# A change to a kernel

A Trainium2 kernel in raw Bass. Each change is traced through the code before it is run; then its result is given, and at the end why.

## The inputs

From the reference program:

~~~python
D_MODEL = 2048
BATCH = 1
SEQ = 256
DEPTH = 1
D_MIX = D_MODEL
HEAD_DIM = 128
ATT_HEADS = (D_MIX // 2) // HEAD_DIM
D_ATT = ATT_HEADS * HEAD_DIM
D_RNN = D_MIX - D_ATT
RNN_BLOCKS = 8
RNN_BLOCK = D_RNN // RNN_BLOCKS
CONV_WIDTH = 4
LRU_C = 8.0
Q_BLOCK = 128
COL_Q = 0
COL_K = COL_Q + D_ATT
COL_V = COL_K + D_ATT
COL_F = COL_V + D_ATT
COL_RX = COL_F + ATT_HEADS
COL_RG = COL_RX + D_RNN
D_IN_PROJ = COL_RG + D_RNN
N_GROUPS = 4
EXPERTS_PER_GROUP = 8
N_EXPERTS = N_GROUPS * EXPERTS_PER_GROUP
TOP_K_INNER = 2
D_EXPERT = D_MODEL // 8
D_PLE = 256
FORGET_BIAS_INIT = 2.0
EPS = 1e-6
N_HEADS_DIFF = 6
N_HEADS_MOBA = 4
N_HEADS_DIL = 6
N_SELF_HEADS = N_HEADS_DIFF + N_HEADS_MOBA + N_HEADS_DIL
W_DIFF = N_HEADS_DIFF * HEAD_DIM
W_MOBA = N_HEADS_MOBA * HEAD_DIM
W_DIL = N_HEADS_DIL * HEAD_DIM
MIX_WIDTH = W_DIFF + W_MOBA + W_DIL
DIFF_QK_DIM = HEAD_DIM // 2
MOBA_BLOCK = 256
MOBA_TOPK = 3
MOBA_Q_CHUNK = 64
DIL_PAIRS = ((128, 1), (512, 4), (2048, 16))
N_MEM = 256
def setup_inputs(seed=0):
    out = dict(first_inputs(seed))
    for name, value in second_inputs(seed + 1).items():
        if name != "x":
            out[name + "_2"] = value
    return out
def setup_inputs(seed=0):
    import zlib
    import numpy as np
    out = dict(_drawn_inputs(seed))
    spreads = {}
    factors = {'mix_norm': 3.053,
     'q_norm': 5.334,
     'k_norm': 5.74,
     'b_rec_gate': 8.0,
     'b_in_gate': 8.0,
     'ple_norm': 8.0,
     'g_mix_2': 3.879,
     'diff_lambda_2': 5.557,
     'diff_subln_2': 6.719,
     'g_cross_2': 8.0,
     'g_mem_2': 8.0,
     'g_ffn_2': 4.649,
     'conv_b_2': 31.081,
     'g_final_2': 7.756}
    for name, (base, spread) in spreads.items():
        noise = np.random.default_rng([zlib.crc32(name.encode()), seed]).standard_normal(out[name].shape)
        drawn = base * np.exp(spread * noise) if base else spread * noise
        out[name] = __import__('jax').numpy.asarray(drawn.astype(out[name].dtype))
    for name, factor in factors.items():
        out[name] = (out[name] * factor).astype(out[name].dtype)
    return out
~~~

## The kernel

This version passes the check below. Parts that the changes do not touch are left out, as marked.

~~~python
import math
from contextlib import ExitStack
import numpy as np
import concourse.bass as bass
from concourse import mybir
F32 = mybir.dt.float32
F32R = mybir.dt.float32r
BF16 = mybir.dt.bfloat16
I32 = mybir.dt.int32
ALU = mybir.AluOpType
ACT = mybir.ActivationFunctionType
AX_X = mybir.AxisListType.X
P = 128
# ... lines 14 to 17 left out
HEADS1 = 8
# ... lines 19 to 24 left out
N_SELF = N_DIFF + N_MOBA + N_DIL
# ... lines 26 to 63 left out
NORM2 = 8
# ... lines 65 to 73 left out
class Count:
    def __init__(self):
        self.n, self.i, self.per, self.end = 0, None, 0, 0
# ... lines 77 to 81 left out
    def at(self, k=0, div=1, mul=1):
        v = (self.n + k) // div * mul
        if self.i is None:
            return v
        assert self.per % div == 0
        turn = self.per // div * mul
        return self.i * turn + (v - self.start * turn)
def program(nc, I, out):
    ctx = ExitStack()
    with ctx:
        def sb(name, shape, dt=F32):
            return ctx.enter_context(nc.sbuf_tensor(name, shape, dt))
        def sem(name):
            return ctx.enter_context(nc.semaphore(name))
        h = sb("h", [P, TT, D])
        vec = sb("vec", [P, N_VEC])
        ident = sb("ident", [P, P])
        mean = sb("mean", [P, P])
        eps = sb("eps", [P, 1])
        warm = sb("warm", [P, 1])
        lam = sb("lam", [P, 8])
        gain_q = sb("gain_q", [P, KT])
        ss = sb("ss", [P, TT])
        ss_parts = sb("ss_parts", [P, 2, TT])
        rms = sb("rms", [P, TT])
        rstd2 = sb("rstd2", [P, 2, TT])
# ... lines 108 to 114 stand in the diff
        size = (nc.sbuf_usable_end - base) // 32 * 32 - 64
        def at(name, kb, shape, dt=F32):
            off = int(kb * 1024)
            assert off + (2 if dt == BF16 else 4) * int(np.prod(shape[1:])) <= size, (name, off, shape, size)
            return nc.alloc_sbuf_tensor_at(name, shape, dt, offset=base + off)
        raw = at("raw", 0, [P, RING, CHUNK])
        wlo = at("wlo", 0, [P, RING, CHUNK], F32R)
        whi = at("whi", 32, [P, RING, CHUNK], F32R)
        mw = at("mw", 0, [P, 2 * RING, CHUNK])
        xhl = at("xhl", 64, [P, 2, KT, S], F32R)
        xh, xl = xhl[:, 0, :, :], xhl[:, 1, :, :]
        xg = at("xg", 64, [P, 2, KT, 2 * P])
        xT = at("xT", 64, [P, KT, S])
        junk_f = at("junk_f", 66, [P, TT, 1536])
# ... lines 129 to 135 left out
        qk1 = at("qk1", 0, [P, 16, S])
        sq1 = at("sq1", 16, [P, 16, S])
        v1 = at("v1", 16, [P, TT, 1024])
        rxp = at("rxp", 32, [P, RNN_T, 4 + S])
        a_t = at("a_t", 32, [P, RNN_T, S])
        rxc = at("rxc", 41, [P, RNN_T, S])
        gel = at("gel", 49, [P, RNN_T, S])
        r_t = at("r_t", 57, [P, RNN_T, S])
        i_t = at("i_t", 65, [P, RNN_T, S])
        w_rec = at("w_rec", 73, [P, RNN_T, P])
        w_ing = at("w_ing", 77, [P, RNN_T, P])
        negsel = at("negsel", 81, [P, HEADS1, P])
        causal = at("causal", 85, [P, S])
        c_cum = at("c_cum", 86, [P, S])
# ... lines 150 to 159 stand in the diff
        den = at("den", 76, [P, 2, 512])
        z_f = at("z_f", 69, [8, S])
        z_n = at("z_n", 70, [8, S])
        z_y = at("z_y", 71, [8, S])
        z_z = at("z_z", 72, [8, S])
        z_q = at("z_q", 57, [8, S])
        z_s = at("z_s", 58, [8, S])
        z_1 = at("z_1", 59, [8, S])
        t1 = [at("sneg1", 57, [P, 2, 512]), at("e1", 61, [P, 2, 512]), at("pt1", 65, [P, 2, 512])]
        rt_raw = at("rt_raw", 73, [P, KT * N_ROUTER + 92])
        rt_hi = at("rt_hi", 76, [P, KT * N_ROUTER + 92], F32R)
        rt_lo = at("rt_lo", 79, [P, KT * N_ROUTER + 92], F32R)
        lgT = at("lgT", 16, [P, S])
        lg = at("lg", 17, [P, TT, N_ROUTER])
# ... lines 174 to 221 left out
        bias = at("bias", 48, [P, N_SELF, S])
# ... lines 223 to 251 left out
        ps = [ctx.enter_context(nc.psum_tensor(f"ps{b}", [P, 512], F32)) for b in range(2)]
        wide_banks = dict(score=[acc[b][:, k * 512:(k + 1) * 512] for b in range(2) for k in range(2)], probs=tp, outs=ps)
        beside_blocks = dict(score=ps, probs=tp[0:1], outs=tp[1:2])
# ... lines 255 to 277 left out
        sq_ready, ms_mm, ms_root, qk_ready = sem("sq_ready"), sem("ms_mm"), sem("ms_root"), sem("qk_ready")
        inv_ready, inv_hi, inv_lo, inv_mm = (sem(n) for n in ("inv_ready", "inv_hi", "inv_lo", "inv_mm"))
# ... lines 280 to 456 left out
        def _(pool):
# ... lines 458 to 471 left out
            pool.dma_start(negsel[:, :, :], I["negsel"]).then_inc(late_in, 16)
# ... lines 473 to 478 left out
            pool.wait_ge(o_lo, HEADS1)
# ... lines 480 to 491 left out
            pool.dma_start(bias[:, :, :], diagonals).then_inc(b_in, 16)
            pool.wait_ge(o_mm, HEADS1 + 1)
# ... lines 494 to 501 left out
        M1 = HEADS1
# ... lines 503 to 516 left out
        AT = [dict(units=HEADS1, comps=[1] * HEADS1, causal=True, m0=0, u0=0, t=t1, held=2, **beside_blocks),
              dict(units=N_SELF, comps=comps2, causal=True, m0=M1, u0=HEADS1, t=t2, held=2, **beside_blocks),
              dict(units=N_MEM_HEADS, comps=[1] * N_MEM_HEADS, causal=False, m0=M1 + M2, u0=HEADS1 + N_SELF, t=t3, held=4,
                   score=[acc[1 - V_BANK][:, 0:512], acc[1 - V_BANK][:, 512:1024], ps[0], ps[1]], probs=tp, outs=ps)]
# ... lines 521 to 536 left out
        last_sum = [tp[0][:, :], tp[1][:, :], ps[0][:, :], ps[1][:, :], acc[1][:, 0:512], acc[1][:, 512:1024], ps[0][:, :], ps[1][:, :]]
        slots_tp = [tp[0], tp[1], ps[1]]
# ... lines 539 to 544 left out
        def _(pe):
# ... lines 546 to 548 left out
            def three(o, wh, wl, ah_, al_, first, last, weights_stationary):
# ... lines 550 to 552 left out
                for j, (w, a) in enumerate(pairs):
                    lhsT, rhs = (w, a) if weights_stationary else (a, w)
                    mm = pe.matmul(o, lhsT, rhs, start=first and j == 0, stop=last and j == 2, skip_group_check=True)
# ... lines 556 to 567 left out
            def both_terms(out, wh, wl, ahl, k, first, last, tiles):
                for ct in range(tiles):
                    pe.matmul(out(ct).rearrange("p (m n) -> p m n", m=2), wh[:, ct * P:ct * P + P], ahl[:, :, k, :], start=first,
                              stop=False, skip_group_check=True)
                for ct in range(tiles):
                    mm = pe.matmul(out(ct)[:, S:2 * S], wl[:, ct * P:ct * P + P], ahl[:, 0, k, :], start=False, stop=last,
                                   skip_group_check=True)
# ... lines 575 to 643 left out
            def spread_rows():
                pe.wait_ge(n_diag, spreads.n + 1)
                for t in range(TT):
                    mm = pe.matmul(ps[1][:, t * P:t * P + P], mean[:, :], diag[:, t, :], start=True, stop=True,
                                   skip_group_check=True)
                mm.then_inc(n_spread, 1)
                spreads.n += 1
            def run_in(count):
                for _ in range(count):
                    pe.matmul(ps[0][:, 0:P], mean[:, :], mean[:, :], start=True, stop=True, skip_group_check=True)
# ... lines 654 to 683 left out
            def scored(a, s, operands, scores_extra=None):
                A = AT[a]
                for c in range(A["comps"][s]):
# ... lines 687 to 692 left out
                    for t, (c0, c1, _) in enumerate(spans(A)):
                        w = c1 - c0
                        mm = pe.matmul(o[:, c0:c1], q[:, t * P:t * P + P], k[:, 0:w], start=True,
                                       stop=scores_extra is None, skip_group_check=True)
# ... lines 697 to 709 left out
            def valued(a, u, v):
# ... lines 711 to 717 left out
                if A["causal"]:
                    pe.matmul(o[:, 0:S], v(0), pt[:, 0:S], start=True, stop=False, skip_group_check=True)
                    mm = pe.matmul(o[:, P:S], v(1), pt[:, S:S + P], start=False, stop=True, skip_group_check=True)
                else:
                    pe.matmul(o[:, 0:S], v(0), pt[:, 0:S], start=True, stop=False, skip_group_check=True)
                    mm = pe.matmul(o[:, 0:S], v(1), pt[:, S:2 * S], start=False, stop=True, skip_group_check=True)
# ... lines 724 to 742 left out
            pe.matmul(ps[0][0:N_SELF, 0:384], tab[:, :], onehot[:, :], start=True, stop=True).then_inc(b_mm, 1)
# ... lines 744 to 748 left out
            for t in range(RNN_T):
                if t >= 2:
                    pe.wait_ge(gate_read, t - 1)
                pe.matmul(ps[t % 2][:, 0:S], w_rec[:, t, :], rxc[:, t, :], start=True, stop=True, skip_group_check=True)
                pe.matmul(ps[t % 2][:, S:2 * S], w_ing[:, t, :], rxc[:, t, :], start=True, stop=True,
                          skip_group_check=True).then_inc(gate_mm, 1)
            with pe.Fori(1, 4) as j:
                n.enter(j, 8, 1)
                bl.enter(j, 2, 1)
                features(xhl)
                n.leave(3)
                bl.leave(3)
            pe.wait_ge(f_split, 1)
            for k in range(KT):
                mm = three(tp[0][:, 0:S], f_hi[:, k * 8:k * 8 + P], f_lo[:, k * 8:k * 8 + P], xh[:, k, :], xl[:, k, :],
# ... lines 764 to 787 stand in the diff
                if c < 6:
                    qk_spread(c + 2)
            tokens(current, before=means)
            tokens(current, before=spreads_on)
            pe.wait_ge(c_ready, 1)
            pe.wait_ge(late_in, 48)
            def minus_c(u, o, w):
                return pe.matmul(o, negsel[:, u, :], c_cum[:, 0:w], start=False, stop=True, skip_group_check=True)
            rg_out, rg = [], Count()
            def rg_blocks(s, half):
                for _ in range(FILL1[s] - 1 if half else 1):
                    c = rg.n % 4
                    if c == 0:
                        rg_out.append(take())
                    feature_chunk(rg_out[-1], xhl, c)
                    rg.n += 1
            pe.wait_ge(qk_ready, 8)
            attend(0, lambda u, c: (qk1[:, u, :], qk1[:, HEADS1 + u, :]),
                   lambda u: lambda kt: v1[:, kt, u * P:u * P + P], minus_c, rg_blocks)
            def mix1(k):
                if k < HEADS1:
                    return o1[:, 0, k, :], o1[:, 1, k, :]
                return rnn_h[:, k - HEADS1, :], rnn_l[:, k - HEADS1, :]
            def mix1_ready(c):
                if c < HEADS1 // 2:
# ... lines 813 to 826 left out
            for k in range(KT):
# ... lines 828 to 830 left out
                mm = three(ps[0][:, 0:S], rt_hi[:, w], rt_lo[:, w], xh[:, k, :], xl[:, k, :], k == 0, k == KT - 1, True)
            mm.then_inc(rt_mm, 1)
            pe.wait_ge(rt_copy, 1)
            for t in range(TT):
                mm = pe.transpose(ps[1][:, t * P:t * P + P], lgT[:, t * P:t * P + P], ident[:, :])
# ... lines 836 to 842 left out
            pe.matmul(ps[0][:, 0:32], tri_b[:, :], taken[:, 0, :], start=True, stop=True, skip_group_check=True)
            pe.matmul(ps[0][:, 32:64], ones_b[:, :], taken[:, 0, :], start=True, stop=False, skip_group_check=True)
            pe.matmul(ps[0][:, 32:64], tri_b[:, :], taken[:, 1, :], start=False, stop=True, skip_group_check=True)
            pe.matmul(ps[0][:, 64:96], ones_b[:, :], taken[:, 0, :], start=True, stop=False, skip_group_check=True)
            pe.matmul(ps[0][:, 64:96], ones_b[:, :], taken[:, 1, :], start=False, stop=True,
                      skip_group_check=True).then_inc(rank_mm, 1)
# ... lines 849 to 858 left out
            def gather(q, k):
# ... lines 860 to 862 left out
                for j in range(2):
                    for m in range(2 * TT):
                        mm = pe.matmul(o[:, j * 2 * P:(j + 1) * 2 * P], x_k[m // TT][:, m % TT, 2 * k + j, :], g_quad[:, q % 2, m % TT, :],
                                       start=m == 0, stop=m == 2 * TT - 1, skip_group_check=True)
# ... lines 867 to 869 left out
            def scatter(g, k):
# ... lines 871 to 874 left out
                pe.matmul(o[:, :], GT[:, g % 2, q], yh[:, cs], start=True, stop=False, skip_group_check=True)
                pe.matmul(o[:, :], GT[:, g % 2, q], yl[:, cs], start=False, stop=True, skip_group_check=True).then_inc(t_done, 1)
            def transpose(g):
# ... lines 878 to 882 left out
                for t in range(TT):
                    mm = pe.matmul(o[:, S + t * P:S + (t + 1) * P], G[:, t, pair_cols(g)], ident_b[:, :], start=True,
                                   stop=True, skip_group_check=True)
                mm.then_inc(t_done, 1)
            def weights():
                o = use()
                for g in range(PAIRS):
                    for m in range(3 * TT):
                        mm = pe.matmul(o[:, 2 * g:2 * g + 2], G[:, m % TT, pair_cols(g)], c3[:, m // TT, m % TT, 2 * g:2 * g + 2],
                                       start=m == 0, stop=m == 3 * TT - 1, skip_group_check=True)
                mm.then_inc(t_done, 1)
            def gate_up(g, c):
# ... lines 895 to 902 left out
                for k in range(8):
                    for e in range(2):
                        r = slice(64 * e, 64 * e + 64)
                        x_e = xg[:, g // 2 % 2, c % 2 * 8 + k, g % 2 * P + 64 * e:g % 2 * P + 64 * e + 64]
                        mm = pe.matmul(ps[0][r, c // 2 * 256:c // 2 * 256 + 256], x_e,
                                       mw[:, s0 + 2 * e + k // 4, k % 4 * 256:(k % 4 + 1) * 256], start=c % 2 == 0 and k == 0,
                                       stop=c % 2 == 1 and k == 7, skip_group_check=True)
                mm.then_inc(w_used, 1)
            def down(g, j):
# ... lines 912 to 921 left out
                for c in range(2):
                    for b in range(2):
                        for e in range(2):
                            r = slice(64 * e, 64 * e + 64)
                            n5 = slice(b * 512, b * 512 + 512)
                            mm = pe.matmul(acc[c][r, n5], hid_t[:, j, r], mw[:, s0 + 2 * e + c, n5], start=j == 0, stop=j == 1,
                                           skip_group_check=True)
# ... lines 929 to 959 left out
            with pe.If(count > 0):
                pe.wait_ge(y_ready, 2 * PAIRS + 2)
                after_steps(pe)
                for k in range(KT // 2):
                    if k >= 2:
                        pe.wait_ge(ov_act, k - 1)
                    for j in range(2):
                        for t in range(TT):
                            pe.matmul(tp[k % 2][:, j * S + t * P:j * S + (t + 1) * P], x_hi[:, t, 2 * k + j, :], ident_r[:, :],
                                      start=True, stop=False, skip_group_check=True)
                            mm = pe.matmul(tp[k % 2][:, j * S + t * P:j * S + (t + 1) * P], x_lo[:, t, 2 * k + j, :], ident_r[:, :],
                                           start=False, stop=True, skip_group_check=True)
                    mm.then_inc(ov_pe, 1)
                pe.wait_ge(ov_act, KT // 2)
                with pe.Fori(0, count) as i:
                    for m in range(2):
                        pe.wait_ge(ov_in, i * 48 + (16 * m + 16))
                        for ht in range(2):
                            for k in range(KT):
                                mm = pe.matmul(ps[m][:, ht * S:(ht + 1) * S], ov_w[:, k, ht * P:(ht + 1) * P], xT[:, k, :],
                                               start=k == 0, stop=k == KT - 1, skip_group_check=True)
# ... lines 981 to 985 left out
                    for k in range(8):
                        if k >= 2:
                            pe.wait_ge(ov_dve, i * OV_DVE + k)
                        for m in range(2):
                            mm = pe.matmul(acc[0][:, k % 2 * 512:k % 2 * 512 + 512],
                                           hid_o[:, m * S + k % 2 * P:m * S + k % 2 * P + P],
                                           w2[:, m * D + k // 2 * 512:m * D + k // 2 * 512 + 512], start=m == 0, stop=m == 1,
                                           skip_group_check=True)
# ... lines 994 to 996 left out
            def last_scatter(k):
# ... lines 998 to 1002 left out
                pe.matmul(last_sum[k], GT[:, (PAIRS - 1) % 2, q], yh[:, cs], start=True, stop=False, skip_group_check=True)
                pe.matmul(last_sum[k], GT[:, (PAIRS - 1) % 2, q], yl[:, cs], start=False, stop=True,
                          skip_group_check=True).then_inc(last_done, 1)
# ... lines 1006 to 1027 left out
            def mixed_chunk(c):
# ... lines 1029 to 1032 left out
                else:
                    pe.wait_ge(o_lo, HEADS1 + 2 * c + 2)
# ... lines 1035 to 1040 left out
                        continue
                    b = bl.n - at2 - 1
                    if b < 0 or i == END2[b]:
                        out_2[:] = [take()]
                        b += 1
                    c = i - (END2[b - 1] if b else 0)
                    if BLOCKS2[b][0] == QK:
                        feature_chunk(out_2[0], xhl, c)
                    else:
                        token_chunk(out_2[0], current, c)
                    if n.n - n2 == END2[-1]:
                        out_2.clear()
            def projected(s, half):
                for blocks, u in ((SCORES2, s), (VALUES2, s - 2)):
                    if half == (blocks is VALUES2) and u in blocks:
# ... lines 1056 to 1062 stand in the diff
                    m = M1 + N_DIFF + s
                    pe.wait_ge(o_sq, 2 * g + 2)
                    pe.wait_ge(s_max, m)
                    pe.matmul(ps[(m + 1) % 2][:, :], mean[:, :], qk2[:, N_DIFF + 2 * g:N_DIFF + 2 * g + 2, :].rearrange("p a b -> p (a b)"),
                              start=True, stop=True, skip_group_check=True).then_inc(ms_mm, 1)
                projections(FILL2[s] // 2 if half else (FILL2[s] + 1) // 2)
            projections(FIRST2)
            attend(1, operands2, lambda u: lambda kt: v2[:, kt, V_TILE[u] * P:V_TILE[u] * P + P], None, beside_heads, projected)
            for c in (6, 7):
                mixed_chunk(c)
            pe.wait_ge(mem_in, 32)
            tokens(mixed, before=beside(mem, lambda g: None))
            tokens(mixed)
            def mem_rows(c):
                if c == 6:
# ... lines 1078 to 1109 left out
            tokens(heads3, 2, lambda c: pe.wait_ge(o_lo, HEADS1 + N_SELF + 2 * c + 2))
# ... lines 1111 to 1132 left out
        def _(act):
# ... lines 1134 to 1138 left out
            def split(k):
# ... lines 1140 to 1145 left out
                act.activation(whi[:, m % RING, :], raw[:, m % RING, :], ACT.Copy).then_inc(hi_ready, 1)
# ... lines 1147 to 1150 left out
            def own(ins):
                ins.then_inc(act_step, 1)
                steps.n += 1
# ... lines 1154 to 1156 left out
            def norm_rows(src, junk):
# ... lines 1158 to 1162 left out
                act.activation(rms[:, :], ss[:, :], ACT.Sqrt, bias=eps[:, 0:1], scale=1.0 / D).then_inc(n_rms, 1)
            def early_rows(junk):
                act.activation(junk, h[:, 0, 0:1536], ACT.Square, accum_out=ss_parts[:, 0, 0:1]).then_inc(n_early, 1)
            def late_rows(junk):
# ... lines 1167 to 1170 left out
                act.activation(rms[:, :], ss[:, :], ACT.Sqrt, bias=eps[:, 0:1], scale=1.0 / D).then_inc(n_rms, 1)
            def norm_part(hi, g):
                k = norms.n
                act.wait_ge(n_tp, 8 * k + g + 1)
                for j in range(2):
                    kt = 2 * g + j
                    o = act.activation(hi[:, kt, :], tp[g % 2][:, j * S:(j + 1) * S], ACT.Copy,
# ... lines 1178 to 1192 left out
            def exps(a, s):
                A = AT[a]
                sneg, e, _ = A["t"]
                for c in range(A["comps"][s]):
# ... lines 1197 to 1201 left out
                    for t, (c0, c1, _) in enumerate(spans(A)):
                        o = act.activation(dst[:, c0:c1], sneg[:, m % 2, c0:c1], ACT.Exp,
                                           bias=stat[:, m % 2, t:t + 1], scale=-1.0,
                                           accum_out=stat[:, m % 2, 2 + t:3 + t])
                    o.then_inc(s_exp, 1)
            def copied(a, u):
# ... lines 1208 to 1213 left out
                act.activation(pt[:, u % A["held"], 0:w], bank(A, "probs", u)[:, 0:w], ACT.Copy).then_inc(pt_copy, 1)
# ... lines 1215 to 1227 left out
            act.activation(warm[:, :], eps[:, :], ACT.Copy)
# ... lines 1229 to 1234 left out
                    split(g // 2 + 1)
                elif g == 7:
                    consume(1)
            norm_parts(xh, first_splits)
            consume(3)
            for i in range(4):
                act.wait_ge(x_in[i], 32)
            norm_rows(h, hs[:, 0, :])
            consume(4)
            consume(8)
            bl.n += 4
            act.wait_ge(lam_y, 1)
            act.activation(lru_t[:, 1, :], lru_t[:, 0, :], ACT.Exp, scale=-1.0).then_inc(lam_e, 1)
            act.wait_ge(lam_dot, 2)
# ... lines 1249 to 1255 stand in the diff
                act.activation(r_t[:, t, :], ps[t % 2][:, 0:S], ACT.Sigmoid, bias=col(V_BREC + t))
                act.activation(i_t[:, t, :], ps[t % 2][:, S:2 * S], ACT.Sigmoid, bias=col(V_BIN + t)).then_inc(gate_read, 1)
            def decay(b):
                two_t = slice(2 * b, 2 * b + 2)
                act.wait_ge(la_ready, b + 1)
                act.activation(a_t[:, two_t, :], r_t[:, two_t, :], ACT.Exp, scale=-1.0)
                act.activation(r_t[:, two_t, :], r_t[:, two_t, :], ACT.Tanh).then_inc(a_ready, 1)
            def root(b):
                two_t = slice(2 * b, 2 * b + 2)
                act.wait_ge(lru_q, b + 1)
                act.activation(r_t[:, two_t, :], r_t[:, two_t, :], ACT.Sqrt).then_inc(lru_root, 1)
            def squares(b):
                for c in range(2):
                    act.wait_ge(acc_free[bl.n % 2], bl.n // 2 + 1)
                    bl.n += 1
                act.activation(sq1[:, 4 * b:4 * b + 4, :], qk1[:, 4 * b:4 * b + 4, :], ACT.Square).then_inc(sq_ready, 1)
# ... lines 1272 to 1275 left out
            consume(4)
            root(0)
            decay(1)
            consume(4)
            squares(1)
            root(1)
            consume(4)
            decay(2)
            consume(4)
            squares(2)
            root(2)
            decay(3)
            consume(4)
            root(3)
            squares(3)
# ... lines 1291 to 1301 stand in the diff
                act.wait_ge(o_mm, u + 1)
                act.activation(o1[:, 0, u, :], bank(AT[0], "outs", u)[:, 0:S], ACT.Copy).then_inc(o_hi, 1)
            def gelu(tiles, blocks):
                for _ in range(blocks):
                    act.wait_ge(acc_free[bl.n % 2], bl.n // 2 + 1)
                    bl.n += 1
                act.activation(gel[:, tiles, :], gel[:, tiles, :], ACT.Gelu_apprx_tanh).then_inc(gel_ready, 1)
            def rg_blocks(s, half):
                consume(FILL1[s] - 1 if half else 1)
                if half and s == HEADS1:
                    gelu(slice(0, 6), 3)
            attend(0, out1, rg_blocks)
            act.wait_ge(rnn_ready, 1)
            act.activation(rnn_h[:, 0:6, :], gel[:, 0:6, :], ACT.Copy).then_inc(rnn_hi, 1)
            gelu(slice(6, 8), 1)
            act.wait_ge(rnn_ready, 2)
            act.activation(rnn_h[:, 6:8, :], gel[:, 6:8, :], ACT.Copy).then_inc(rnn_hi, 1)
# ... lines 1319 to 1321 left out
            act.activation(rt_hi[:, :], rt_raw[:, :], ACT.Copy).then_inc(rt_e, 1)
            consume(8)
            act.wait_ge(p_in, 16)
            act.activation(pT_h[:, :, :], pT[:, :, :], ACT.Copy).then_inc(rt_e, 1)
# ... lines 1326 to 1331 left out
            act.activation(warm[:, :], eps[:, :], ACT.Sqrt)
# ... lines 1333 to 1339 left out
            act.activation(lgT[:, :], ps[0][:, 0:S], ACT.Copy).then_inc(rt_copy, 1)
            def embedded(b):
                act.wait_ge(chunk_used, n.n + 1)
                act.activation(upb[:, :, b * 512:(b + 1) * 512], acc[bl.n % 2][:, :].rearrange("p (t n) -> p t n", t=TT),
                               ACT.Copy).then_inc(acc_free[bl.n % 2], 1)
# ... lines 1345 to 1347 left out
            for t in range(TT):
                act.activation(x_hi[:, t, :, :], h[:, t, :].rearrange("p (q k) -> p k q", k=KT), ACT.Copy,
# ... lines 1350 to 1358 left out
            def quad_slots(q):
                act.activation(g_quad[:, q % 2, :, :], G[:, :, q * 2 * P:(q + 1) * 2 * P], ACT.Copy).then_inc(quad_ready, 1)
            def gathered(q, k):
                act.wait_ge(t_done, tu.n + 1)
                b = tu.n % 3
                for j in range(2):
                    o = act.activation(xg[:, q % 2, 2 * k + j, :], slots_tp[b][:, j * 2 * P:(j + 1) * 2 * P], ACT.Copy,
# ... lines 1366 to 1368 left out
            def evict(g):
                act.wait_ge(w_ready, 1)
                act.wait_ge(w_used, STEPS * (g + 1))
                for b in range(2):
                    act.activation(yh[:, b * 1024:(b + 1) * 1024], acc[b][:, :], ACT.Copy,
                                   scale=w_slot[:, g:g + 1]).then_inc(y_hi, 1)
            def transposed(g):
                b = tu.n % 3
                act.wait_ge(t_done, tu.n + 1)
                act.activation(hid_t[:, :, :].rearrange("p a b -> p (a b)"), slots_tp[b][:, 0:S], ACT.Copy).then_inc(hid_lo, 1)
                act.activation(GT[:, g % 2, :], slots_tp[b][:, S:2 * S], ACT.Copy).then_inc(t_read[b], 1)
# ... lines 1380 to 1393 left out
            for g in range(PAIRS):
# ... lines 1395 to 1401 left out
                act.activation(sg[:, g % 2, :], ps[0][:, 0:256], ACT.Silu).then_inc(silu_ready, 1)
# ... lines 1403 to 1409 left out
            def evict_last():
                for k in range(4):
# ... lines 1412 to 1415 left out
                    act.activation(yh[:, k * 512:(k + 1) * 512], acc[k // 2][:, k % 2 * 512:k % 2 * 512 + 512], ACT.Copy,
# ... lines 1417 to 1423 left out
            with act.If(count > 0):
                after_steps(act)
                for k in range(KT // 2):
                    act.wait_ge(ov_pe, k + 1)
                    for j in range(2):
                        o = act.activation(xT[:, 2 * k + j, :], tp[k % 2][:, j * S:(j + 1) * S], ACT.Copy,
                                           scale=gain_q[:, 2 * k + j:2 * k + j + 1])
                    o.then_inc(ov_act, 1)
                with act.Fori(0, count) as i:
                    act.wait_ge(ov_pe, i * OV_PE + (OV_X + 1))
                    act.activation(sg.rearrange("p a b -> p (a b)"), ps[0][:, :], ACT.Silu).then_inc(ov_act, 1)
# ... lines 1435 to 1458 left out
            norms.n += 1
            h_done()
            norm_rows(h, hs[:, 0, :])
            consume(6)
            bl.n += 20
            def out2(u):
                q, k = tiles2(u)
                act.wait_ge(o_mm, HEADS1 + u + 1)
                if u < N_DIFF:
                    act.wait_ge(o_lo, HEADS1 + u + 1)
                    act.activation(qk2[:, k, :], qk2[:, q, :], ACT.Square).then_inc(o_sq, 1)
                else:
                    act.activation(qkr[:, k, :], bank(AT[1], "outs", u)[:, 0:S], ACT.Copy).then_inc(o_hi, 1)
            def beside_heads(s, half):
# ... lines 1473 to 1479 stand in the diff
                    act.wait_ge(qk_ready, 8 + g)
                    act.activation(qkr[:, N_DIFF + 2 * g - 2:N_DIFF + 2 * g, :], qk2[:, 2 * g - 2:2 * g, :], ACT.Copy).then_inc(rnn_hi, 1)
                consume(FILL2[s] // 2 if half else (FILL2[s] + 1) // 2)
            consume(FIRST2)
            attend(1, out2, beside=beside_heads)
            consume(2)
            norm_parts(xh, lambda g: consume(1))
            act.wait_ge(mem_in, 32)
            norm_rows(mem, junk_a[:, :])
            consume(16)
            bl.n += 4
            norm_parts(hh_, lambda g: consume(1))
            h_done()
            norm_rows(h, junk_c[:, 0, :])
            consume(8)
            bl.n += 5
            def out3(u):
                act.wait_ge(o_mm, HEADS1 + N_SELF + u + 1)
                act.activation(hh_[:, u, :], bank(AT[2], "outs", u)[:, 0:S], ACT.Copy).then_inc(o_hi, 1)
# ... lines 1499 to 1513 left out
            def hidden2(dst, first=False):
# ... lines 1515 to 1527 left out
                act.activation(dst, af[:, :, :], ACT.Copy).then_inc(a_hi, 1)
# ... lines 1529 to 1542 left out
            for b in range(4):
                if b < 3:
                    consume(FF_T // 2)
                else:
# ... lines 1547 to 1549 left out
                    act.activation(warm[:, :], eps[:, :], ACT.Sqrt)
# ... lines 1551 to 1556 left out
            act.activation(h[:, 1, 0:1536], h[:, 1, 0:1536], ACT.Copy,
                           scale=rstd2[:, (rows.n - 1) % 2, 1:2]).then_inc(fin_scaled, 1)
        @block.vector
        def _(dve):
# ... lines 1561 to 1565 left out
            def split(k):
# ... lines 1567 to 1570 left out
                dve.tensor_tensor(wlo[:, m % RING, :], raw[:, m % RING, :], whi[:, m % RING, :],
                                  ALU.subtract).then_inc(lo_ready, 1)
# ... lines 1573 to 1576 left out
            def own(ins):
                ins.then_inc(dve_step, 1)
                steps.n += 1
            def mine():
                dve.wait_ge(dve_step, steps.at())
# ... lines 1582 to 1584 left out
            def norm_rows(src, junk, spread=True):
# ... lines 1586 to 1590 left out
                dve.reciprocal(rstd2[:, k % 2, :], rms[:, :]).then_inc(n_inv, 1)
# ... lines 1592 to 1600 left out
            def late_rows(junk, early):
# ... lines 1602 to 1610 left out
                dve.reciprocal(rstd2[:, k % 2, :], rms[:, :]).then_inc(n_inv, 1)
            def take_rows():
                spreads.n += 1
                dve.wait_ge(n_spread, spreads.n)
                own(dve.tensor_scalar(rowR[:, :], ps[1][:, 0:S], float(P), None, ALU.mult))
# ... lines 1616 to 1632 left out
            def norm_part(hi, lo, g):
                k = norms.n
                dve.wait_ge(n_hi, 8 * k + g + 1)
                for j in range(2):
                    kt = 2 * g + j
                    o = dve.scalar_tensor_tensor(lo[:, kt, :], tp[g % 2][:, j * S:(j + 1) * S],
                                                 col(V_GAIN + k * KT + kt), hi[:, kt, :], ALU.mult, ALU.subtract)
# ... lines 1640 to 1658 left out
            def log1p(y, z, q, s, r):
                own(dve.tensor_scalar(z, y, 2.0, None, ALU.add))
                mine()
                own(dve.reciprocal(z, z))
# ... lines 1663 to 1707 left out
            def finish(A, u, f, e, sneg):
# ... lines 1709 to 1711 left out
                for c in range(2 if two_c else 1):
                    own(dve.reciprocal(rsum[:, (m + c) % 2, :], stat[:, (m + c) % 2, 2:4]))
                mine()
                if two_c:
                    own(dve.tensor_scalar(rsum[:, (m + 1) % 2, :], rsum[:, (m + 1) % 2, :], lam[:, 5:6], None, ALU.mult))
                for t, (c0, c1, _) in enumerate(spans(A)):
                    d = e[:, u % A["held"], c0:c1]
                    o = dve.tensor_scalar(d, d, rsum[:, m % 2, t:t + 1], None, ALU.mult)
                    if two_c:
                        own(o)
                if two_c:
                    mine()
                    for t, (c0, c1, _) in enumerate(spans(A)):
                        d = e[:, u % A["held"], c0:c1]
                        o = dve.scalar_tensor_tensor(d, sneg[:, (m + 1) % 2, c0:c1], rsum[:, (m + 1) % 2, t:t + 1], d,
                                                     ALU.mult, ALU.add)
                o.then_inc(p_ready, 1)
            own(dve.memset(eps[:, :], EPS))
# ... lines 1730 to 1738 stand in the diff
                if g == 1:
                    split(0)
                    split(1)
                elif g in (3, 5):
                    split(g // 2 + 1)
                elif g == 7:
                    consume(1)
            norm_parts(xh, xl, first_splits)
            consume(3)
            for i in range(4):
                dve.wait_ge(x_in[i], 32)
            dve.wait_ge(ident_in, 16)
            norm_rows(h, hs[:, 1, :])
            consume(4)
# ... lines 1753 to 1779 left out
            dve.scalar_tensor_tensor(frev[:, :], ps[0][0:N_SELF, 0:384], iscale[:, 0:1], addend[:, :],
# ... lines 1781 to 1796 left out
            own(dve.tensor_tensor(lam[:, 4:5], lam[:, 2:3], lam[:, 3:4], ALU.subtract))
# ... lines 1798 to 1802 left out
            dve.tensor_tensor(f_lo[:, :], f_raw[:, :], f_hi[:, :], ALU.subtract).then_inc(f_split, 1)
# ... lines 1804 to 1810 left out
            def one_less(b):
# ... lines 1812 to 1817 left out
                own(dve.reciprocal(d, d))
# ... lines 1819 to 1853 left out
            from_rows(qk1[:, 14:16, :])
            scan(3)
            def values(b):
                dve.wait_ge(chunk_used, n.n)
                dve.tensor_tensor(v1[:, :, b * 512:(b + 1) * 512], acc[bl.n % 2][:, :].rearrange("p (t n) -> p t n", t=TT),
                                  by_token(0, 512), ALU.mult).then_inc(acc_free[bl.n % 2], 1)
                bl.n += 1
            consume(4)
            dve.wait_ge(f_done, 1)
            own(dve.tensor_tensor(z_f[:, :], tp[0][0:8, 0:S], rowR[0:8, :], ALU.mult))
            mine()
            own(dve.tensor_scalar(z_f[:, :], z_f[:, :], vec[0:8, V_BF:V_BF + 1], None, ALU.add))
            mine()
            own(dve.tensor_scalar(z_n[:, :], z_f[:, :], -1.0, None, ALU.mult))
            mine()
# ... lines 1869 to 1883 stand in the diff
                dve.wait_ge(inv_mm, i + 1)
                two_h = qk1[:, 2 * g:2 * g + 2, :].rearrange("p a b -> p (a b)")
                dve.scalar_tensor_tensor(two_h, two_h, qg[:, 0:1] if g < 4 else col(V_KN), ps[i % 2][:, :],
                                         ALU.mult, ALU.mult).then_inc(qk_ready, 1)
                if i == 2:
                    n.n -= 1
                    values(0)
                    n.n += 1
            consume(2)
            values(1)
            def out1(u):
                dve.wait_ge(o_hi, u + 1)
                dve.tensor_tensor(o1[:, 1, u, :], bank(AT[0], "outs", u)[:, 0:S], o1[:, 0, u, :], ALU.subtract).then_inc(o_lo, 1)
            def gated(tiles, part):
# ... lines 1898 to 1900 left out
            def low(tiles, part):
                dve.wait_ge(rnn_hi, part)
                dve.tensor_tensor(rnn_l[:, tiles, :], gel[:, tiles, :], rnn_h[:, tiles, :], ALU.subtract).then_inc(rnn_lo, 1)
# ... lines 1904 to 1919 left out
            for b in range(4):
# ... lines 1921 to 1928 left out
                if b == 1:
                    dve.wait_ge(rt_e, 1)
                    dve.tensor_tensor(rt_lo[:, :], rt_raw[:, :], rt_hi[:, :], ALU.subtract).then_inc(rt_split, 1)
                if b == 2:
                    dve.wait_ge(rt_e, 2)
                    dve.tensor_tensor(pT_l[:, :, :], pT[:, :, :], pT_h[:, :, :], ALU.subtract).then_inc(pT_ready, 1)
# ... lines 1935 to 1947 left out
            lg_ps = ps[1][:, 0:S].rearrange("p (t n) -> p t n", t=TT)[:, :, 0:N_ROUTER]
# ... lines 1949 to 1965 left out
            dve.tensor_tensor(g_sh[:, :, :], gl, per(0, [P, TT, N_GROUPS]), ALU.subtract).then_inc(rt_read, 1)
# ... lines 1967 to 1980 left out
            dve.tensor_tensor(r_s[:, 6, :], r_s[:, 4, :], r_s[:, 2, :], ALU.subtract).then_inc(rt_read, 1)
# ... lines 1982 to 1990 left out
            def low_rows(t):
                dve.wait_ge(xh_ready, t + 1)
                dve.scalar_tensor_tensor(x_lo[:, t, :, :], h[:, t, :].rearrange("p (q k) -> p k q", k=KT), rstd2[:, 1, t:t + 1],
                                         x_hi[:, t, :, :], ALU.mult, ALU.subtract).then_inc(xl_ready, 1)
            low_rows(0)
            dve.wait_ge(rank_mm, 1)
            rank = ps[0][:, 0:64].rearrange("p (t e) -> p t e", t=TT)
# ... lines 1998 to 2011 left out
            own(dve.reciprocal(r_s[:, 10, :], r_s[:, 9, :]))
# ... lines 2013 to 2020 left out
            own(dve.tensor_copy(over[:, 0, :], ps[0][:, 64:96]))
# ... lines 2022 to 2025 left out
            own(dve.tensor_tensor(c_rest[:, :, :], comb[:, :, :], c3[:, 0, :, :], ALU.subtract))
# ... lines 2027 to 2029 left out
            own(dve.tensor_tensor(c3[:, 2, :, :], c_rest[:, :, :], c3[:, 1, :, :], ALU.subtract))
# ... lines 2031 to 2073 left out
            def evict(g):
                for b in range(2):
                    dve.wait_ge(y_hi, 2 * g + b + 1)
                    cs = slice(b * 1024, (b + 1) * 1024)
                    dve.scalar_tensor_tensor(yl[:, cs], acc[b][:, :], w_slot[:, g:g + 1], yh[:, cs], ALU.mult,
                                             ALU.subtract).then_inc(y_ready, 1)
# ... lines 2080 to 2086 left out
            for g in range(PAIRS):
# ... lines 2088 to 2092 left out
                dve.tensor_tensor(hid[:, g % 2, :], sg[:, g % 2, :], ps[0][:, 256:512], ALU.mult).then_inc(hid_ready, 1)
# ... lines 2094 to 2098 left out
            def evict_last():
                for k in range(4):
                    dve.wait_ge(y_hi, 2 * (PAIRS - 1) + k + 1)
                    cs = slice(k * 512, (k + 1) * 512)
                    dve.scalar_tensor_tensor(yl[:, cs], acc[k // 2][:, k % 2 * 512:k % 2 * 512 + 512], w_slot[:, PAIRS - 1:PAIRS],
                                             yh[:, cs], ALU.mult, ALU.subtract).then_inc(y_ready, 1)
# ... lines 2105 to 2110 left out
            with dve.If(count > 0):
                after_steps(dve)
                with dve.Fori(0, count) as i:
# ... lines 2114 to 2116 left out
                    dve.tensor_tensor(hid.rearrange("p a b -> p (a b)"), sg.rearrange("p a b -> p (a b)"), ps[1][:, :],
# ... lines 2118 to 2187 left out
                                  by_token(3, 512), ALU.mult).then_inc(acc_free[bl.n % 2], 1)
                bl.n += 1
            def projections(count):
                for _ in range(count):
                    consume(1)
                    if ev.n < len(BLOCKS2) and n.n - n2 >= END2[ev.n] + LAG2:
                        projected()
            def out2(u):
                q, k = tiles2(u)
                o = bank(AT[1], "outs", u)[:, 0:S]
                if u < N_DIFF:
                    dve.wait_ge(o_mm, HEADS1 + u + 1)
                    dve.tensor_copy(qk2[:, q, :], o).then_inc(o_lo, 1)
                else:
# ... lines 2202 to 2208 stand in the diff
                two_h = qk2[:, 2 * g:2 * g + 2, :].rearrange("p a b -> p (a b)")
                dve.scalar_tensor_tensor(two_h, two_h, qg[:, 1:2], root, ALU.mult, ALU.mult).then_inc(qk_ready, 1)
            def normed_low(g):
                dve.wait_ge(rnn_hi, 2 + g + 1)
                dve.tensor_tensor(qkr[:, 2 * g:2 * g + 2, :], qk2[:, 2 * g:2 * g + 2, :], qkr[:, N_DIFF + 2 * g:N_DIFF + 2 * g + 2, :],
                                  ALU.subtract).then_inc(rnn_lo, 1)
            def beside_heads(s):
                g = s - NORM2
                projections((FILL2[s] + 1) // 2)
                if 0 <= g < N_DIFF // 2:
                    normed(g)
                if 1 <= g <= N_DIFF // 2:
                    normed_low(g - 1)
                projections(FILL2[s] // 2)
# ... lines 2223 to 2226 left out
            attend(1, lambda u: bias[:, u, :], lambda u: DIFF_SCALE if u < N_DIFF else HEAD_SCALE, out2, beside_heads, True)
# ... lines 2228 to 2263 left out
            def out3(u):
                dve.wait_ge(o_hi, HEADS1 + N_SELF - N_DIFF + u + 1)
                dve.tensor_tensor(hl_[:, u, :], bank(AT[2], "outs", u)[:, 0:S], hh_[:, u, :], ALU.subtract).then_inc(o_lo, 1)
# ... lines 2267 to 2279 left out
            def hidden2(t0, hi, lo, first=False):
# ... lines 2281 to 2318 left out
                dve.tensor_tensor(lo, af[:, :, :], hi, ALU.subtract).then_inc(a_lo, 1)
# ... lines 2320 to 2366 left out
def _constants():
# ... lines 2368 to 2372 left out
    neg = np.zeros((P, HEADS1, P), np.float32)
    for u in range(HEADS1):
        neg[u, u, :] = -1.0
    c["negsel"] = neg
# ... lines 2377 to 2397 left out
def kernel(**inputs):
# ... lines 2399 to 2407 left out
    forget[:HEADS1, 0] = a["b_forget"][0]
# ... lines 2409 to 2414 left out
    arrays["w_f"] = rows(a["w_in"][0][:, COL_F:COL_F + HEADS1])
# ... lines 2416 to 2426 left out
~~~

## The check

Each version is built for the chip and then run in the instruction-level simulator with its race detector on. The run must end, and the outputs must be finite and agree with the reference within bounds. A version can fail by a data race, a semaphore race, a deadlock, NaN or inf, wrong values, a read of memory that it has not written, or a refusal by the build. The simulator fills memory that was never written with NaN and refuses most reads of bytes that still belong to an earlier tile.

## Change 1, to the kernel above

~~~diff
--- before.py
+++ after.py
@@ -108,7 +108,6 @@
         sp8 = sb("sp8", [P, RNN_T])
         lru_t = sb("lru_t", [P, 6, RNN_T])
         qg = sb("qg", [P, 2])
-        pick = sb("pick", [P, 16])
         stat = sb("stat", [P, 2, 4])
         rsum = sb("rsum", [P, 2, 2])
         base = (nc.sbuf_base + 31) // 32 * 32
@@ -150,10 +149,10 @@
         f_raw = at("f_raw", 87, [P, KT * 8 + 120])
         f_hi = at("f_hi", 88, [P, KT * 8 + 120], F32R)
         f_lo = at("f_lo", 89, [P, KT * 8 + 120], F32R)
-        turn = at("turn", 49, [8, HEADS1, P], F32R)
-        inv = at("inv", 53, [8, 512])
-        inv_l = at("inv_l", 53, [8, 512], F32R)
-        inv_h = at("inv_h", 55, [8, 512], F32R)
+        turn = at("turn", 49, [P, 4, P], F32R)
+        inv = at("inv", 51, [P, 2, 512])
+        inv_l = at("inv_l", 51, [P, 2, 512], F32R)
+        inv_h = at("inv_h", 24, [P, 2, 512], F32R)
         o1 = at("o1", 0, [P, 2, HEADS1, S], F32R)
         rnn_h = at("rnn_h", 32, [P, RNN_T, S], F32R)
         rnn_l = at("rnn_l", 49, [P, RNN_T, S], F32R)
@@ -764,24 +763,25 @@
                            k == 0, k == KT - 1, True)
             mm.then_inc(f_done, 1)
             pe.wait_ge(gate_read, RNN_T)
-            def qk_mean(g):
-                pe.wait_ge(sq_ready, g // 2 + 1)
-                mm = pe.matmul(ps[0][0:8, :], pick[:, 7 - g:15 - g], sq1[:, 2 * g:2 * g + 2, :].rearrange("p a b -> p (a b)"),
-                               start=g == 0, stop=g == 7, skip_group_check=True)
-                if g == 7:
-                    mm.then_inc(ms_mm, 1)
+            def qk_means(b):
+                pe.wait_ge(sq_ready, 2 * b + 2)
+                for j in range(4):
+                    g = 4 * b + j
+                    mm = pe.matmul(ps[b][32 * j:32 * j + 32, :], mean[:, 0:32], sq1[:, 2 * g:2 * g + 2, :].rearrange("p a b -> p (a b)"),
+                                   start=True, stop=True, skip_group_check=True)
+                mm.then_inc(ms_mm, 1)
             def qk_spread(i):
-                if i == 0:
-                    pe.wait_ge(inv_lo, 1)
+                if i < 2:
+                    pe.wait_ge(inv_lo, i + 1)
                 if i >= 2:
                     pe.wait_ge(qk_ready, i - 1)
                 g = QK_ORDER[i]
-                pe.matmul(ps[i % 2][:, :], turn[:, g, :], inv_h[:, :], start=True, stop=False, skip_group_check=True)
-                pe.matmul(ps[i % 2][:, :], turn[:, g, :], inv_l[:, :], start=False, stop=True,
+                pe.matmul(ps[i % 2][:, :], turn[:, g % 4, :], inv_h[:, g // 4, :], start=True, stop=False, skip_group_check=True)
+                pe.matmul(ps[i % 2][:, :], turn[:, g % 4, :], inv_l[:, g // 4, :], start=False, stop=True,
                           skip_group_check=True).then_inc(inv_mm, 1)
             def means(c):
-                for g in range(2 * c, 2 * c + 2) if c < 4 else ():
-                    qk_mean(g)
+                if c in (1, 3):
+                    qk_means(c // 2)
                 if c >= 6:
                     qk_spread(c - 6)
             def spreads_on(c):
@@ -1056,7 +1056,7 @@
                         i = at2 + blocks[u]
                         pe.wait_ge(acc_free[i % 2], i // 2 + 1)
                 if half == 0 and NORM2 < s <= NORM2 + N_DIFF // 2:
-                    pe.wait_ge(ms_root, 1 + s - NORM2)
+                    pe.wait_ge(ms_root, 2 + s - NORM2)
             def beside_heads(s, half):
                 g = s - NORM2
                 if half == 0 and 0 <= g < N_DIFF // 2:
@@ -1249,7 +1249,6 @@
             act.activation(lam[:, 2:4], lam[:, 0:2], ACT.Exp).then_inc(lam_e, 1)
             act.wait_ge(late_in, 48)
             act.activation(f_hi[:, :], f_raw[:, :], ACT.Copy).then_inc(f_z, 1)
-            act.activation(turn[:, :, :], negsel[0:8, :, :], ACT.Copy)
             consume(8)
             for t in range(RNN_T):
                 act.wait_ge(gate_mm, t + 1)
@@ -1291,11 +1290,13 @@
             consume(4)
             act.wait_ge(f_abs, 1)
             act.activation(z_y[:, :], z_n[:, :], ACT.Exp, scale=-1.0).then_inc(f_y, 1)
-            act.wait_ge(ms_mm, 1)
-            act.activation(inv[:, :], ps[0][0:8, :], ACT.Sqrt, bias=eps[0:8, 0:1]).then_inc(ms_root, 1)
+            for b in range(2):
+                act.wait_ge(ms_mm, b + 1)
+                act.activation(inv[:, b, :], ps[b][:, :], ACT.Sqrt, bias=eps[:, 0:1]).then_inc(ms_root, 1)
             consume(1)
-            act.wait_ge(inv_ready, 1)
-            act.activation(inv_h[:, :], inv[:, :], ACT.Copy).then_inc(inv_hi, 1)
+            for b in range(2):
+                act.wait_ge(inv_ready, b + 1)
+                act.activation(inv_h[:, b, :], inv[:, b, :], ACT.Copy).then_inc(inv_hi, 1)
             consume(11)
             bl.n += 2
             def out1(u):
@@ -1473,7 +1474,7 @@
                 g = s - NORM2
                 if half == 0 and 0 <= g < N_DIFF // 2:
                     m = M1 + N_DIFF + s
-                    act.wait_ge(ms_mm, 1 + g + 1)
+                    act.wait_ge(ms_mm, 2 + g + 1)
                     act.activation(qk2[:, N_DIFF + 2 * g:N_DIFF + 2 * g + 2, :].rearrange("p a b -> p (a b)"), ps[(m + 1) % 2][:, :],
                                    ACT.Sqrt, bias=eps[:, 0:1]).then_inc(ms_root, 1)
                 if half == 0 and 1 <= g <= N_DIFF // 2:
@@ -1730,9 +1731,6 @@
             own(dve.memset(mean[:, :], 1.0 / P))
             own(dve.memset(c_cum[:, :], 0.0))
             own(dve.memset(rxp[:, :, 0:4], 0.0))
-            own(dve.memset(pick[:, :], 0.0))
-            mine()
-            own(dve.memset(pick[:, 7:8], 1.0 / P))
             dve.memset(f_raw[:, KT * 8:], 0.0).then_inc(consts, 1)
             dve.wait_ge(vec_in, 16)
             def first_splits(g):
@@ -1869,15 +1867,21 @@
             dve.tensor_tensor(z_n[:, :], z_n[:, :], z_f[:, :], ALU.max).then_inc(f_abs, 1)
             dve.wait_ge(f_y, 1)
             own(dve.memset(z_1[:, :], 1.0))
+            own(dve.memset(turn[:, :, :], 0.0))
+            mine()
+            for j in range(4):
+                own(dve.memset(turn[32 * j:32 * j + 1, j, :], -1.0))
             log1p(z_y[:, :], z_z[:, :], z_q[:, :], z_s[:, :], z_n[:, :])
             own(dve.scalar_tensor_tensor(z_f[:, :], z_f[:, :], 0.0, z_n[:, :], ALU.min, ALU.subtract))
             mine()
             dve.tensor_tensor_scan(c_cum[0:8, :], z_1[:, :], z_f[:, :], 0.0, ALU.mult, ALU.add).then_inc(c_ready, 1)
-            dve.wait_ge(ms_root, 1)
-            dve.reciprocal(inv[:, :], inv[:, :]).then_inc(inv_ready, 1)
+            for b in range(2):
+                dve.wait_ge(ms_root, b + 1)
+                dve.reciprocal(inv[:, b, :], inv[:, b, :]).then_inc(inv_ready, 1)
             consume(1)
-            dve.wait_ge(inv_hi, 1)
-            dve.tensor_tensor(inv_l[:, :], inv[:, :], inv_h[:, :], ALU.subtract).then_inc(inv_lo, 1)
+            for b in range(2):
+                dve.wait_ge(inv_hi, b + 1)
+                dve.tensor_tensor(inv_l[:, b, :], inv[:, b, :], inv_h[:, b, :], ALU.subtract).then_inc(inv_lo, 1)
             consume(1)
             for i, g in enumerate(QK_ORDER):
                 consume(1)
@@ -2202,7 +2206,7 @@
                     dve.wait_ge(o_hi, HEADS1 + u - N_DIFF + 1)
                     dve.tensor_tensor(qkr[:, q, :], o, qkr[:, k, :], ALU.subtract).then_inc(o_lo, 1)
             def normed(g):
-                dve.wait_ge(ms_root, 1 + g + 1)
+                dve.wait_ge(ms_root, 2 + g + 1)
                 root = qk2[:, N_DIFF + 2 * g:N_DIFF + 2 * g + 2, :].rearrange("p a b -> p (a b)")
                 own(dve.reciprocal(root, root))
                 mine()
~~~

### Trace

1. Hunks, in order.
 - `pick` is removed from SBUF.
 - `turn` becomes [P,4,P] at 49, `inv`/`inv_l` [P,2,512] at 51, and `inv_h` [P,2,512] at 24 (KiB from one base).
 - PE: `qk_mean` becomes `qk_means(b)`, into `ps[0]` and `ps[1]` in 32-row strips. `qk_spread` waits `inv_lo` 1 and 2 and indexes `g % 4`, `g // 4`.
 - Layer-two waits on `ms_root` and `ms_mm` rise by one (PE, ACT, DVE).
 - ACT: the copy into `turn` goes; sqrt and the high split run twice.
 - DVE: the `pick` memsets and one `mine()` go; `turn` is built by memsets; reciprocal and low split run twice.

2. Space and overlap. `turn` is 4·128·4 = 2048 bytes, 49 to 51. `inv` is 2·512·4 = 4096 bytes, 51 to 55. `inv_h` covers 24 to 28. The old names covered 49 to 57, so `turn` and `inv` sit inside bytes the old scheme already reserved against `gel` (49 to 57), though on 128 partitions instead of 8. `gel` spans all partitions, and the old `turn` was written earlier, before the gates; the old `inv` at 53 was written at the same point as the new one. `z_q`, `z_s`, `z_1` begin at 57, above the end of `inv`. The unit for `rxc` ends at 49.

3. Does `inv_h` at 24 destroy something live? `sq1` runs 16 to 32, so 24 to 28 holds its tiles 8 to 11, read by `qk_means(1)` for g = 4 and 5. ACT writes `inv_h[:, 0]` only after its sqrt loop has passed `act.wait_ge(ms_mm, b + 1)` with b = 1. `ms_mm` reaches 2 on the last of the four matmuls, and the Trainium skill's TensorE page has matmuls complete in program order, so all reads of `sq1` are over. `v1` takes 16 to 24 and stops exactly where `inv_h` starts. `values(0)`, run at i == 2 while `inv_h` is still read, therefore misses it. Other tiles at 24 in left-out lines cannot be judged.

4. `qk_means`, by hand. b = 0 at c = 1 waits `sq_ready` 2, meaning `squares(0)` and `squares(1)`, tiles 0 to 7; it reads tiles 0–1, 2–3, 4–5, 6–7. b = 1 at c = 3 waits 4 and reads 8 to 15. The old code waited 2 at c = 1 and 4 at c = 3 as well, so PE stalls no earlier than before. Operands: `mean[:, 0:32]` is K = 128, M = 32, with output rows 0, 32, 64, 96, the legal column tiles. Each `start=True` clears only its own quadrant of the bank, as the PSUM page measures, so the four strips do not disturb each other. Four strips of 32 fill all 128 rows; no row of `inv` is left unwritten.

5. Banks. Is `ps[1]` free at c = 1? The last visible users are the gates, and `pe.wait_ge(gate_read, RNN_T)` stands before these means. ACT reading `ps[0]` may overlap PE writing `ps[1]`, which is another bank. `qk_spread(0)` overwrites `ps[0]` after `inv_lo` 1, which follows `inv_hi` 1, which follows both sqrts on ACT's queue. `qk_spread(1)` overwrites `ps[1]` after `inv_lo` 2. From i = 2 the `qk_ready` wait is unchanged.

6. Selection. Group g = 4b + j lands in `ps[b]` rows 32j to 32j+31, so `inv[32j, b, :]` is its root. `turn[32*j : 32*j+1, j, :]` is −1 and the rest 0, so `turn[:, g % 4]` against `inv_h[:, g // 4]` yields minus the inverse root of group g. The other rows are finite and multiplied by 0. The old `turn` came from `negsel`, also −1, so q and k both keep their negative sign and the product is unchanged.

7. Does spread 0 need half 1? With `inv_lo` at 1 only `inv_l[:, 0]` is certain. `QK_ORDER` is left out. If its first entry were 4 or more, there would be a race. The `qg if g < 4` split shows groups 0 to 3 are q and 4 to 7 k; an order starting 0, 4 fits the waits 1 and 2, and an order starting 0, 1 also would. It stays a small open point.

8. DVE side. The zero memset of `turn` is owned, `mine()` waits for it, then four one-partition memsets start at 0, 32, 64, 96. `log1p` issues its first op and then `mine()`, which covers all four. `inv_lo` is incremented much later, so PE sees `turn` complete. The new memset writes an F32R tile; the Trainium skill does not state a rule for that, and the values −1 and 0 are exact in any rounding.

9. In-place split. The reciprocal on `inv[:, b]` increments `inv_ready`; ACT waits b + 1, copies, and increments `inv_hi`; DVE waits that before writing `inv_l` over `inv`. This chain also orders DVE's own read after its reciprocal. Neither engine places a `consume` between its two halves, so no stage cycle arises: ACT does both sqrts before `consume(1)`, and DVE needs both before its own `consume(1)`.

10. The removed `mine()` before `consts`. Now `eps`, `mean`, `c_cum`, `rxp` and `f_raw` memsets run back to back and only the last increments `consts`. Is `mean` done then? VectorE's queue is strict FIFO, and the next op starts after the pipe empties unless released early; same-engine reads are the documented hazard, not increments. `finish` relies on the same thing where only the second `tensor_scalar` increments `p_ready`. No DVE read of these tiles follows directly. The last-op increment covers them.

11. Counts later. `ms_mm` and `ms_root` stand at 2 after layer one. For g = 0, ACT waits `ms_mm` 3, DVE `ms_root` 3, and PE at s = NORM2 + 1 waits 2 + 1 = 3. For g = 2 all wait 5. The printed users of these semaphores agree. No printed line uses `pick` any more, and `negsel` keeps its `late_in` wait in PE for `minus_c`.

12. Weighing. No certain fault appears. The riskiest new access is the `inv_h` write over `sq1`, closed by `act.wait_ge(ms_mm, b + 1)` reaching 2 first. Remaining doubt lies with `QK_ORDER`, unseen tiles at 24, and the builder's treatment of an F32R memset. The version is expected to pass.

Verdict before the run: it passes the check (chance of passing: 80 in 100).

### Result

The version was refused by the build.

~~~text
AssertionError: memset: ap has dtype dt.float32r, which MEMSET cannot write (the compiler back end fails NEFF generation with NCC_IXCG864, an ISA check); memset a float32 bitcast of the access pattern instead, ap.bitcast(dt.float32), which fills it with the constant's float32 bits (a float32r matmul truncates the low 12 mantissa bits of whatever the tile holds)
  line 2428, in kernel: program(nc, aps, out)
  line 1560, in program: @block.vector
  line 1870, in _: own(dve.memset(turn[:, :, :], 0.0))
~~~

## Trying a fix

The message refuses a VectorE memset at line 1870, `own(dve.memset(turn[:, :, :], 0.0))`, because its output has dtype float32r, which MEMSET cannot write. The change brought this in: `turn` is still allocated as `F32R`, but the ACT copy that used to fill it from `negsel` is gone and memsets replace it. Step 12 left the F32R memset as a doubt, while step 8 looked only at the values. The memset of -1.0 in the loop over `j` has the same output dtype and would be refused next. A repair can have both memsets write `turn` as float32 while the matmuls keep the F32R view. The bits of 0.0 and -1.0 have zero low mantissa bits, so truncation loses nothing. The other printed memsets touched by the change write F32 tiles.

~~~diff
--- before.py
+++ after.py
@@ -1868,8 +1868,8 @@
             dve.wait_ge(f_y, 1)
             own(dve.memset(z_1[:, :], 1.0))
-            own(dve.memset(turn[:, :, :], 0.0))
+            own(dve.memset(turn[:, :, :].bitcast(F32), 0.0))
             mine()
             for j in range(4):
-                own(dve.memset(turn[32 * j:32 * j + 1, j, :], -1.0))
+                own(dve.memset(turn[32 * j:32 * j + 1, j, :].bitcast(F32), -1.0))
             log1p(z_y[:, :], z_z[:, :], z_q[:, :], z_s[:, :], z_n[:, :])
             own(dve.scalar_tensor_tensor(z_f[:, :], z_f[:, :], 0.0, z_n[:, :], ALU.min, ALU.subtract))
~~~

Both memsets now present a float32 output, which is the form the message asks for, and the address, size, order and semaphore counts stay as they were. The matmuls still read `turn` as F32R with exact values. The build stopped before any run, so a second fault may be hidden: the order in `QK_ORDER`, a left-out tile that shares 24 to 28 or 49 to 55, or the matmul output starting at row 96. The traced waits speak for a pass. Chance of passing: 77 in 100.

The patched version passed the check.

The run confirms that both bitcasts satisfy the build and that the version passes in the simulator; it was not run on a chip. The patch cures the fault for the check and gives up no part of the change and no overlap. The cause says that step 8 "looked only at the values"; that step also traced the order of the memsets up to the matmuls. No run tested the change's other hunks alone.

## Why change 1 failed

The rule comes from the builder: MEMSET cannot write a float32r output, whatever the constant, and the dtype is that of the access pattern it is given. Before the change the tile was filled by `act.activation(turn[:, :, :], negsel[0:8, :, :], ACT.Copy)`, an ACTIVATE, so the rule did not apply to it.

On a chip. The build refuses this version, so no program exists and nothing reaches a chip.

The trace in hindsight. Step 8 stood on the failing line and closed it with "the values −1 and 0 are exact in any rounding". The values are indeed exact, but that answers a question of precision, not whether the instruction may write the dtype. Step 12 did list the builder's treatment of an F32R memset as a doubt, but it ranked the `inv_h` write as the riskiest access and expected a pass.

The printed code gave a warning. Every memset shown before the change goes to an F32 tile, such as `eps`, `mean`, `c_cum` and `rxp`. The padding of the forget weights is set in `f_raw`, which is F32, and reaches the F32R tile `f_hi` through `act.activation(f_hi[:, :], f_raw[:, :], ACT.Copy)`. A memset into F32R had no printed precedent.

Step 10 closed on the dropped `mine()` with VectorE's queue order and with `finish` doing the same. The patched version keeps that removal and passed the check, which settles no more than that.

To carry over. When a change fills a float32r tile with `memset` in place of an ACTIVATE copy, check whether MEMSET may write that dtype, separately from whether the constant is exact. In this case it may not, and a float32 bitcast of the access pattern was enough.
